# A change to a kernel

A Trainium2 kernel in Tile. Each change is traced through the code before it is run; then its result is given, and at the end why.

## The inputs

From the reference program:

~~~python
D_MODEL = 1024
BATCH = 1
SEQ = 512
DEPTH = 2
POOL_WINDOWS = (2, 4, 8, 16)
N_POOL_GROUPS = len(POOL_WINDOWS)
POOL_WIDTH = D_MODEL
POOL_GROUP = POOL_WIDTH // N_POOL_GROUPS
SSD_EXPAND = 2
SSD_INNER = SSD_EXPAND * D_MODEL
SSD_HEAD_DIM = 64
SSD_HEADS = SSD_INNER // SSD_HEAD_DIM
SSD_GROUPS = 4
SSD_HEADS_PER_GROUP = SSD_HEADS // SSD_GROUPS
SSD_STATE = 128
SSD_CONV = 5
SSD_CHUNK = 128
SSD_CONV_CH = SSD_INNER + 2 * SSD_GROUPS * SSD_STATE
N_BRANCHES = 2
D_FF = 2816
FFN_CONV = 3
ALPHA = (2 * DEPTH) ** 0.25
BETA = (8 * DEPTH) ** -0.25
LN_EPS = 1e-5
RMS_EPS = 1e-5
IN_SPLITS = (POOL_WIDTH, POOL_WIDTH + SSD_INNER, POOL_WIDTH + SSD_INNER + SSD_CONV_CH,
             POOL_WIDTH + SSD_INNER + SSD_CONV_CH + 2 * SSD_HEADS)
IN_COLS = IN_SPLITS[-1] + N_BRANCHES * D_MODEL
kernel_name = 'hybrid_pool_ssd_convffn_encoder'
_drawn_inputs = setup_inputs
def setup_inputs(seed: int = 0) -> dict:
    key = jax.random.key(seed)
    ks = jax.random.split(key, 21)
    nrm = lambda k, shp, sc: jax.random.normal(k, shp, jnp.float32) * sc
    L = DEPTH
    dt0 = jnp.exp(jax.random.uniform(ks[8], (L, 2, SSD_HEADS), jnp.float32,
                                     np.log(1e-3), np.log(1e-1)))
    return {
        'x': nrm(ks[0], (BATCH, SEQ, D_MODEL), 1.0),
        'w_in': nrm(ks[1], (L, D_MODEL, IN_COLS), D_MODEL ** -0.5),
        'pool_w': nrm(ks[2], (L, N_POOL_GROUPS, POOL_GROUP, POOL_GROUP), POOL_GROUP ** -0.5),
        'pool_scale': 1.0 + nrm(ks[3], (L, POOL_WIDTH), 0.02),
        'ssd_conv_w': nrm(ks[4], (L, SSD_CONV, SSD_CONV_CH), SSD_CONV ** -0.5),
        'ssd_conv_b': nrm(ks[5], (L, SSD_CONV_CH), 0.02),
        'a_log': jnp.log(jax.random.uniform(ks[6], (L, 2, SSD_HEADS), jnp.float32, 1.0, 16.0)),
        'dt_bias': dt0 + jnp.log(-jnp.expm1(-dt0)),
        'd_skip': 1.0 + nrm(ks[7], (L, SSD_HEADS), 0.02),
        'ssd_norm_g': 1.0 + nrm(ks[9], (L, SSD_INNER), 0.02),
        'w_ssd_proj': nrm(ks[10], (L, SSD_INNER, D_MODEL), SSD_INNER ** -0.5),
        'w_out': nrm(ks[11], (L, D_MODEL, D_MODEL), BETA * D_MODEL ** -0.5),
        'ln1_g': 1.0 + nrm(ks[12], (L, D_MODEL), 0.02),
        'ln1_b': nrm(ks[13], (L, D_MODEL), 0.02),
        'w_up': nrm(ks[14], (L, D_MODEL, 2 * D_FF), D_MODEL ** -0.5),
        'ffn_conv_w': nrm(ks[15], (L, FFN_CONV, 2 * D_FF), FFN_CONV ** -0.5),
        'ffn_conv_b': nrm(ks[16], (L, 2 * D_FF), 0.02),
        'w_down': nrm(ks[17], (L, D_FF, D_MODEL), BETA * D_FF ** -0.5),
        'ln2_g': 1.0 + nrm(ks[18], (L, D_MODEL), 0.02),
        'ln2_b': nrm(ks[19], (L, D_MODEL), 0.02),
    }
def setup_inputs(seed=0):
    import zlib
    import numpy as np
    out = dict(_drawn_inputs(seed))
    spreads = {}
    factors = {'pool_scale': 8.0,
     'ssd_conv_b': 6.519,
     'd_skip': 8.0,
     'ssd_norm_g': 8.0,
     'ffn_conv_b': 6.077}
    for name, (base, spread) in spreads.items():
        noise = np.random.default_rng([zlib.crc32(name.encode()), seed]).standard_normal(out[name].shape)
        drawn = base * np.exp(spread * noise) if base else spread * noise
        out[name] = __import__('jax').numpy.asarray(drawn.astype(out[name].dtype))
    for name, factor in factors.items():
        out[name] = (out[name] * factor).astype(out[name].dtype)
    return out
~~~

## The kernel

This version passes the check below. Parts that the changes do not touch are left out, as marked.

~~~python
from contextlib import ExitStack, nullcontext
from functools import partial
import concourse.bass as bass
import concourse.tile as tile
from concourse import mybir
from concourse.masks import make_identity
from concourse._compat import with_exitstack
F32 = mybir.dt.float32
F32R = mybir.dt.float32r
I32 = mybir.dt.int32
AF = mybir.ActivationFunctionType
ALU = mybir.AluOpType
PSUM = bass.MemoryType.PSUM
DRAM = bass.MemoryType.DRAM
P = 128
T = 512
D = 1024
KD = D // P
NCH = T // P
NL = 2
DFF = 2816
KF = DFF // P
ALPHA = (2 * NL) ** 0.25
EPS = 1e-5
WINDOWS = (2, 4, 8, 16)
OFF_Z = 1024
OFF_X = 3072
OFF_B = 5120
OFF_C = 5632
OFF_DT = 6144
OFF_G0 = 6208
OFF_G1 = 7232
NEG = -1.0e30
class WeightStream:
    def __init__(self, nc, tc, pool, plan, ahead, raw_bufs, bufs):
        self.nc, self.tc, self.pool = nc, tc, pool
        self.plan = plan
        self.subs = [(i, j) for i, r in enumerate(plan) for j in r["order"]]
        self.ahead = ahead
        self.raw_bufs, self.bufs = raw_bufs, bufs
        self.raw = {}
        self.done = {}
        self.next_raw = 0
        self.next_sub = 0
        self.pos = 0
        self.seq = []
        self.extra = {}
    def set_order(self, seq):
        self.seq = seq
    def _load(self, i):
        r = self.plan[i]
        raw = self.pool.tile([P, 2048], F32, tag="wraw", name=f"wraw{i}", bufs=self.raw_bufs)
        off = 0
        for src in r["srcs"]:
            _, a, b = src.shape
            self.nc.sync.dma_start(
                raw[:, off : off + a * b].rearrange("p (a b) -> p a b", a=a), src
            )
            off += a * b
        self.raw[i] = raw
    def load(self, n):
        while self.next_raw < n:
            self._load(self.next_raw)
            self.next_raw += 1
    def _split(self, s):
        i, view = self.seq[s]
        self.load(i + 1)
        src = view(self.raw[i])
        _, a, b = src.shape
        if s in self.extra:
            pool, bufs = self.extra[s]
        else:
            pool, bufs = self.pool, self.bufs
        h = pool.tile([P, 1024], F32R, tag="wh", name=f"wh{s}", bufs=bufs)
        l = pool.tile([P, 1024], F32R, tag="wl", name=f"wl{s}", bufs=bufs)
# ... lines 76 to 80 left out
    def fill(self, n):
        with self.tc.high_priority():
            while self.next_sub < min(n, len(self.seq)):
                self._split(self.next_sub)
                self.next_sub += 1
    def get(self, ahead=None):
        self.fill(self.pos + 1 + (self.ahead if ahead is None else ahead))
        r = self.done.pop(self.pos)
        self.pos += 1
        return r
class Job:
    def __init__(self, gen, ready):
        self.gen, self.ready, self.done = gen, ready, False
class Background:
    def __init__(self):
        self.jobs = []
        self.now = 0
    def spawn(self, gen, delay=0):
        job = Job(gen, self.now + delay)
        self.jobs.append(job)
        return job
    def tick(self):
        self.now += 1
        for job in list(self.jobs):
            if job.ready > self.now:
                continue
            try:
                wait = next(job.gen)
            except StopIteration:
                job.done = True
                self.jobs.remove(job)
                continue
            if wait:
                job.ready = self.now + wait
                return
    def finish(self, job):
        while not job.done:
            self.tick()
def weight_plan(l, w_in, pool_w, w_ssd_proj, w_out, w_up, w_down):
    raws, seq = [], []
    def rows(w, k0, k1, c0, c1):
        return w[l, k0 * P : k1 * P, c0:c1].rearrange("(k p) c -> p k c", p=P)
    def add(srcs, views):
        i = len(raws)
        raws.append({"srcs": srcs, "order": range(len(views))})
        return [(i, v) for v in views]
    def shaped(off, a, b):
        return lambda r: r[:, off : off + a * b].rearrange("p (a b) -> p a b", a=a)
    def cols(off, a, b, b0, b1):
        return lambda r: r[:, off : off + a * b].rearrange("p (a b) -> p a b", a=a)[:, :, b0:b1]
    def pair(w, c0):
        return add([rows(w, 0, KD, c0, c0 + 256)],
                   [cols(0, KD, 256, 0, 128), cols(0, KD, 256, 128, 256)])
    def ktiles(w, k0, k1, c0, n):
        return add([rows(w, k0, k1, c0, c0 + n)],
                   [shaped((k - k0) * n, 1024 // n, n) for k in range(k0, k1, 1024 // n)])
    def ssdp(g):
        r = []
        for half in range(2):
            c0 = half * 512
            r += add([rows(w_ssd_proj, 4 * g, 4 * g + 4, c0, c0 + 512)],
                     [cols(0, 4, 512, 0, 256), cols(0, 4, 512, 256, 512)])
        return r
    def bc(g):
        return add([rows(w_in, 0, KD, OFF_B + g * P, OFF_B + (g + 1) * P),
                    rows(w_in, 0, KD, OFF_C + g * P, OFF_C + (g + 1) * P)],
                   [shaped(0, KD, P), shaped(KD * P, KD, P)])
    def unit(u):
        return pair(w_in, OFF_X + 256 * u) + ktiles(w_in, 0, KD, OFF_Z + 256 * u, 256)
    def pooled(g):
        r = pair(w_in, 256 * g)
        r += pair(w_in, OFF_G0 + 256 * g)
        r += add([pool_w[l, g].rearrange("(k p) c -> p k c", p=P)], [shaped(0, 2, 256)])
        return r
    def gated(g):
        return pair(w_in, OFF_G1 + 256 * g)
    def tokens(w, kn):
        r = []
        for half in range(2):
            for k in range(0, kn, 4):
                r += ktiles(w, k, min(k + 4, kn), half * 512, 512)
        return r
    seq += add([rows(w_in, 0, KD, OFF_DT, OFF_DT + 64)], [shaped(0, KD, 64)])
    for g in range(4):
        seq += bc(g) + unit(2 * g) + unit(2 * g + 1)
        if g == 1:
            seq += pooled(0)
        if g > 0:
            seq += ssdp(g - 1)
    seq += pooled(1) + gated(0) + ssdp(3) + gated(1)
    for g in (2, 3):
        seq += pooled(g) + gated(g)
    seq += tokens(w_out, KD)
    for j in range(0, KF, 2):
        a = pair(w_up, j * P)
        b = pair(w_up, DFF + j * P)
        seq += [a[0], b[0], a[1], b[1]]
    seq += tokens(w_down, KF)
    return raws, seq
@with_exitstack
def tile_hybrid_pool_ssd_convffn_encoder(
    ctx: ExitStack,
    tc: tile.TileContext,
    x: bass.AP,
    w_in: bass.AP,
    pool_w: bass.AP,
    pool_scale: bass.AP,
# ... lines 188 to 204 left out
):
# ... lines 206 to 208 left out
    base = ctx.enter_context(tc.tile_pool(name="base", bufs=1))
    psa = ctx.enter_context(tc.tile_pool(name="psa", bufs=4, space=PSUM))
    psb = ctx.enter_context(tc.tile_pool(name="psb", bufs=4, space=PSUM))
    dram = ctx.enter_context(tc.tile_pool(name="dram", bufs=1, space=DRAM))
    def bank_a(name):
        return psa.tile([P, 512], F32, tag="a", name=name)
    def bank_b(name):
        return psb.tile([P, 512], F32, tag="b", name=name)
    ident = base.tile([P, P], F32, name="ident")
    make_identity(nc, ident)
    ones = base.tile([P, P], F32, name="ones")
    nc.gpsimd.memset(ones, 1.0)
    def triangle(name, pattern_step, channel, base_value):
        t = base.tile([P, P], F32, name=name)
        nc.gpsimd.affine_select(
            out=t, in_=ones, pattern=[[pattern_step, P]], compare_op=ALU.is_ge, fill=0.0,
            base=base_value, channel_multiplier=channel,
        )
        return t
    tri_f = triangle("tri_f", 1, -1, 0)
    tri_b = triangle("tri_b", -1, 1, 0)
    after = triangle("after", -1, 1, -1)
    before = triangle("before", 1, -1, -1)
    ctx.enter_context(tc.manual_schedule(engines={mybir.EngineType.PE}))
    raws, seq = [], []
# ... lines 234 to 237 left out
    wpool = ctx.enter_context(tc.tile_pool(name="wpool", bufs=1))
    ws = WeightStream(nc, tc, wpool, raws, 2, 2, 3)
    ws.set_order(seq)
    xts = {}
    def new_xt(tag):
        xts["h"] = base.tile([P, KD, T], F32R, tag="xth", name=f"xth{tag}")
        xts["l"] = base.tile([P, KD, T], F32R, tag="xtl", name=f"xtl{tag}")
    def mm3(ps, ah, al, bh, bl, first, last):
        nc.tensor.matmul(ps, lhsT=ah, rhs=bh, start=first, stop=False)
        nc.tensor.matmul(ps, lhsT=ah, rhs=bl, start=False, stop=False)
        nc.tensor.matmul(ps, lhsT=al, rhs=bh, start=False, stop=last)
    def transpose_x(c, k0, xc, tag):
        ps = bank_b(f"xtp{tag}_{c}_{k0}")
# ... lines 251 to 262 left out
    def queue_transposes(c, xc, tag):
        for k0 in (0, 4):
            xq.append(partial(transpose_x, c, k0, xc, tag))
    def param_rows(name, srcs):
        t = small.tile([P, P], F32, tag=name, name=f"{name}c")
        o = 0
        for s in srcs:
            nc.gpsimd.dma_start(t[o : o + s.shape[0], :], s)
            o += s.shape[0]
        return t, o
    def columns(tn):
        t, n = tn
        ps = bank_b("colp")
        nc.tensor.transpose(ps[:, :n], t[:n, :], ident[:n, :n])
        nc.vector.tensor_copy(t[:, :n], ps[:, :n])
    small = ctx.enter_context(tc.tile_pool(name="small", bufs=1))
    acd = [dram.tile([64, T], F32, name=f"acd{l}") for l in range(NL)]
    xsp = dram.tile([T, D], F32, name="xsp")
    bg = Background()
    xq = []
    def feature_tiles(name, n):
        tiles = []
        for i in range(n):
            wh, wl = ws.get()
            ps = bank_a(f"{name}{i}")
            for k in range(KD):
                mm3(ps[: wh.shape[2], :], wh[:, k, :], wl[:, k, :], xts["h"][:, k, :],
                    xts["l"][:, k, :], k == 0, k == KD - 1)
                if k % 2:
                    bg.tick()
            tiles.append(ps)
        return tiles
    def first_tiles(name, n, fresh=False):
        tiles = [bank_a(f"{name}{i}") for i in range(n)]
        def transpose_to(left):
            while len(xq) > left:
                done = xq.pop(0)()
            return done
        got = [ws.get(0)] if fresh else []
# ... lines 302 to 305 left out
        for t0, before in (
            (0, {(0, n - 1): 4, (1, n - 2): 2, (1, n - 1): 1}), (256, {(0, n - 1): 0})
        ):
# ... lines 309 to 319 left out
    def conv(dst, ps, taps, bias):
        mid = len(taps) // 2
        nc.scalar.activation(dst, ps, AF.Identity, bias=bias, scale=taps[mid])
        for j, tap in enumerate(taps):
            s = j - mid
            if s == 0:
                continue
            o0, o1 = max(0, -s), T - max(0, s)
            nc.vector.scalar_tensor_tensor(
                dst[:, o0:o1], ps[:, o0 + s : o1 + s], tap, dst[:, o0:o1],
                op0=ALU.mult, op1=ALU.add,
            )
    def rsqrt(pool, v, name):
        n = v.shape[1]
        i = pool.tile([P, n], I32, tag="rsi", name=f"rsi{name}", bufs=2)
        t = pool.tile([P, n], F32, tag="rst", name=f"rst{name}", bufs=2)
        nc.vector.tensor_scalar(i, v.bitcast(I32), 1, None, op0=ALU.arith_shift_right)
        nc.vector.tensor_scalar(i, i, -1.0, float(0x5F3759DF), op0=ALU.mult, op1=ALU.add)
        y = i.bitcast(F32)
        for _ in range(3):
            nc.vector.tensor_tensor(t, y, y, op=ALU.mult)
            nc.vector.scalar_tensor_tensor(t, t, -0.5, v, op0=ALU.mult, op1=ALU.mult)
            nc.vector.scalar_tensor_tensor(y, t, 1.5, y, op0=ALU.add, op1=ALU.mult)
        return y
    def token_projection(l, name, src_h, src_l, kn, xcs, lnp, gt, bt, finish, final=False):
        sts = []
        for c in range(NCH):
            n = 4 if final and c == NCH - 1 else 2
            sts.append(lnp.tile([P, n, 6], F32, tag=f"st{c}", name=f"st{name}{c}"))
        eps = lnp.tile([P, 1], F32, tag="eps", name=f"eps{name}")
        nc.vector.memset(eps, EPS)
        warm = lnp.tile([P, 1], F32, tag="warm", name=f"warm{name}")
        def root(c, mv):
            v = mv[:, 1:2]
            r = lnp.tile([P, 3], F32, tag="root", name=f"root{name}{c}", bufs=2)
            y, t = r[:, 0:1], r[:, 1:2]
            nc.scalar.activation(t, v, AF.Sqrt, bias=eps)
            nc.vector.reciprocal(y, t)
            nc.vector.tensor_scalar(v, v, EPS, y, op0=ALU.add, op1=ALU.mult)
            nc.vector.tensor_scalar(t, v, y, -0.5, op0=ALU.mult, op1=ALU.mult)
            nc.vector.scalar_tensor_tensor(y, t, 1.5, y, op0=ALU.add, op1=ALU.mult)
            return y
        def pieces(half, c):
            if final and half == 1 and c == NCH - 1:
                return [slice(0, 256), slice(256, 512)]
            return [slice(0, 512)]
        def project(half, c, k, wh, wl, cols=None):
            s = slice(c * P, (c + 1) * P)
            for p in cols or pieces(half, c):
                ps = banks[c] if p.start == 0 else extra_bank
                mm3(ps[:, p], src_h[k][:, s], src_l[k][:, s], wh[:, p], wl[:, p],
                    k == 0, k == kn - 1)
        def residual(c, half, cols, ps):
            c0, c1 = half * 512 + cols.start, half * 512 + cols.stop
            xs = xcs[c][:, c0:c1]
            nc.vector.scalar_tensor_tensor(
                xs, xs, ALPHA, ps[:, cols], op0=ALU.mult, op1=ALU.add
            )
            n = D // sts[c].shape[1]
            for o in range(c0, c1, n):
                nc.vector.bn_stats(sts[c][:, o // n, :], xcs[c][:, o : o + n])
# ... lines 381 to 384 left out
        for half in range(2):
# ... lines 386 to 398 left out
            for c in range(NCH):
# ... lines 400 to 414 left out
                with tc.high_priority():
                    xc = xcs[c]
                    mv = lnp.tile([P, 2], F32, tag="mv", name=f"mv{name}{c}", bufs=2)
# ... lines 418 to 438 left out
    xip = xin_ctx.enter_context(tc.tile_pool(name="xip", bufs=1, side="right"))
    with tc.high_priority():
        for c in range(NCH):
            xc = xip.tile([P, D], F32, tag=f"x{c}", name=f"xi{c}")
# ... lines 443 to 446 left out
    edge = base.tile([P, 4, 2, 8], F32, name="edge")
    for gi, w in enumerate(WINDOWS):
        half = w // 2
        for t in range(half):
            nc.gpsimd.memset(edge[:, gi, 0, t : t + 1], 1.0 / (t + half))
            nc.gpsimd.memset(edge[:, gi, 1, t : t + 1], 1.0 / (w - t))
    for l in range(NL):
        fw = ffn_conv_w[l].rearrange("j (t p) -> (j t) p", p=P)
# ... lines 455 to 462 left out
        pcw, pcb, pf0, pf1 = [t for t, _ in prows]
        dtb = small.tile([P, 64], F32, tag="dtb", name=f"dtb{l}")
        nc.gpsimd.dma_start(dtb, dt_bias[l].rearrange("d h -> (d h)").partition_broadcast(P))
        nea = small.tile([P, 64], F32, tag="nea", name=f"nea{l}")
        nc.gpsimd.dma_start(nea, a_log[l].rearrange("d h -> (d h)").partition_broadcast(P))
        dsk = small.tile([P, 32], F32, tag="dsk", name=f"dsk{l}")
        nc.gpsimd.dma_start(dsk, d_skip[l].partition_broadcast(P))
        def xbc_taps(ft):
            return [pcw[:, j * 24 + ft : j * 24 + ft + 1] for j in range(5)]
        def xbc_bias(ft):
            return pcb[:, ft : ft + 1]
        mix = ExitStack()
        accp = mix.enter_context(tc.tile_pool(name=f"accp{l}", bufs=1))
        acc = accp.tile([P, KD, T], F32, name=f"acc{l}")
        dt_ctx = ExitStack()
        ssd_ctx = ExitStack()
        sp = ssd_ctx.enter_context(tc.tile_pool(name=f"sp{l}", bufs=1))
        def conv_silu(ps, ft, name, tag="cv", bufs=2):
            cv = sp.tile([P, T], F32, tag=tag, name=name, bufs=bufs)
            conv(cv, ps, xbc_taps(ft), xbc_bias(ft))
            nc.scalar.activation(cv, cv, AF.Silu)
            return cv
        def transpose_tokens(src, name):
            ps = bank_b(name)
            for c in range(NCH):
                nc.tensor.transpose(
                    ps[:, c * P : (c + 1) * P], src[:, c * P : (c + 1) * P], ident
                )
            return ps.rearrange("p (c n) -> p c n", c=NCH)
        grp = {}
        def make_bc(g, tiles):
            bt = conv_silu(tiles[0], 16 + g, f"bt{l}_{g}")
            ct = sp.tile([P, T], F32, tag="ct", name=f"ct{l}_{g}", bufs=2)
            conv(ct, tiles[1], xbc_taps(20 + g), xbc_bias(20 + g))
            nc.scalar.activation(ct, ct, AF.Silu)
            return bg.spawn(bc_job(g, bt, ct), 10)
        def bc_job(g, bt, ct):
            btok = sp.tile([P, NCH, P], F32, tag="btok", name=f"btok{l}_{g}", bufs=2)
            nc.scalar.copy(btok, transpose_tokens(bt, f"btp{l}_{g}"))
            yield 1
            ps = bank_b(f"scp{l}_{g}")
            for c in range(NCH):
                s = slice(c * P, (c + 1) * P)
                nc.tensor.matmul(ps[:, s], lhsT=bt[:, s], rhs=ct[:, s], start=True, stop=True)
            sct = sp.tile([P, T], F32, tag="sct", name=f"sct{l}_{g}", bufs=2)
            nc.scalar.copy(sct, ps)
            yield 1
            grp[g] = (ct, btok, sct)
        dts = {}
        def dt_job(ps):
            raw = dtp.tile([64, T], F32, tag="dtraw", name=f"dtraw{l}")
# ... lines 514 to 521 left out
            def t(name, keep=False):
                if keep:
                    return small.tile(shp, F32, tag=name, name=f"{name}{l}")
                return dtp.tile(shp, F32, tag=name, name=f"{name}{l}")
            v = t("dtv")
            nc.vector.tensor_tensor(
                v, pt[:, :256].rearrange("p (c h) -> p c h", c=NCH),
                dtb[:, None, :].broadcast_to(shp), op=ALU.add,
            )
            e = t("dte")
            nc.vector.scalar_tensor_tensor(e, v, -1.0, v, op0=ALU.mult, op1=ALU.min)
            nc.scalar.activation(e, e, AF.Exp)
            den = t("dtd")
            nc.vector.tensor_scalar(den, e, 2.0, None, op0=ALU.add)
            nc.vector.reciprocal(den, den)
            s = t("dts")
# ... lines 538 to 542 left out
            for n in (13, 11, 9, 7, 5, 3):
                nc.vector.scalar_tensor_tensor(
                    p, p, 1.0 / n, q, op0=ALU.add, op1=ALU.mult
                )
            nc.vector.scalar_tensor_tensor(p, p, 1.0, s, op0=ALU.add, op1=ALU.mult)
# ... lines 548 to 562 left out
            rows = dtp.tile([64, T], F32, tag="acr", name=f"acr{l}")
# ... lines 564 to 571 left out
            pcv = pc[:, :256].rearrange("p (c h) -> p c h", c=NCH)
            ef = t("ef", True)
            nc.scalar.activation(ef, pcv, AF.Exp)
            lnd = t("lnd")
            nc.vector.tensor_scalar(lnd, dt, 1.0e-37, None, op0=ALU.max)
            nc.scalar.activation(lnd, lnd, AF.Ln)
            nac = t("nac", True)
            nc.vector.tensor_tensor(nac, lnd, pcv, op=ALU.subtract)
            yield 3
            pw = bank_b(f"wstp{l}")
            for d, tri in ((0, after), (1, before)):
                nc.tensor.matmul(
                    pw[:, d * 128 : (d + 1) * 128].rearrange("p (c h) -> p c h", c=NCH),
                    lhsT=tri, rhs=adt[:, :, d * 32 : (d + 1) * 32], start=True, stop=True,
                )
            wst = t("wst", True)
            nc.scalar.activation(
                wst.rearrange("p c (d h) -> p d c h", d=2),
# ... lines 590 to 594 left out
            nc.tensor.matmul(
                po[:, :256], lhsT=ones, rhs=adt.rearrange("p c h -> p (c h)"),
                start=True, stop=True,
            )
            pov = po[:, :256].rearrange("p (c h) -> p c h", c=NCH)
            tot = small.tile([P, 2, 2, 32], F32, tag="tot", name=f"tot{l}")
# ... lines 601 to 606 left out
        zst = {}
        def x_job(u, i, cv, xtok):
            nc.scalar.copy(
                xtok[:, :, i * P : (i + 1) * P], transpose_tokens(cv, f"xt{l}_{u}_{i}")
            )
            yield 1
        def unit(u):
            nm = f"{l}_{u}"
            xtok = sp.tile([P, NCH, 256], F32, tag="xtok", name=f"xtok{nm}", bufs=2)
            xjobs = []
            for i in range(2):
                (xps,) = feature_tiles(f"xp{nm}_{i}_", 1)
                cv = conv_silu(xps, 2 * u + i, f"xc{nm}_{i}")
                xjobs.append(bg.spawn(x_job(u, i, cv, xtok), 11))
            zs = sp.tile([P, NCH, 256], F32, tag="zs", name=f"zs{nm}", bufs=3)
            wz = [ws.get() for _ in range(2)]
            for cc in range(2):
                ps = bank_a(f"zp{nm}_{cc}")
                for ci in range(2):
                    c = 2 * cc + ci
                    s = slice(c * P, (c + 1) * P)
                    for k in range(KD):
                        wh, wl = wz[k // 4]
                        mm3(ps[:, ci * 256 : (ci + 1) * 256], xts["h"][:, k, s], xts["l"][:, k, s],
                            wh[:, k % 4, :], wl[:, k % 4, :], k == 0, k == KD - 1)
                        if k % 4 == 3:
                            bg.tick()
                nc.scalar.activation(
                    zs[:, 2 * cc : 2 * cc + 2, :],
                    ps.rearrange("p (c n) -> p c n", c=2), AF.Silu,
                )
            return bg.spawn(unit_job(u, xtok, zs, xjobs), 1)
        ytiles = {}
        heads_done = [0]
        def heads_job():
            while not dts:
                yield 0
            nac = dts["nac"]
            ms = {}
            def decay(h):
                m = sp.tile([P, 2, T], F32, tag="m", name=f"m{l}_{h}", bufs=3)
                nc.scalar.dma_start(
                    m, acd[l].rearrange("(d h) t -> d h t", d=2)[:, h, :].partition_broadcast(P)
                )
                for d in range(2):
                    mv = m[:, d].rearrange("p (c t) -> p c t", c=NCH)
                    nc.gpsimd.affine_select(
                        out=mv, in_=mv, pattern=[[0, NCH], [1 - 2 * d, P]],
                        compare_op=ALU.is_ge, fill=NEG, base=0, channel_multiplier=2 * d - 1,
                    )
                    for c in range(NCH):
                        mc = m[:, d, c * P : (c + 1) * P]
                        col = d * 32 + h
                        nc.scalar.activation(mc, mc, AF.Exp, bias=nac[:, c, col : col + 1])
                nc.vector.tensor_tensor(m[:, 0], m[:, 0], m[:, 1], op=ALU.add)
                ms[h] = (m, bg.now)
            for h in range(3):
                decay(h)
            for h in range(32):
                u, hh = h // 4, h % 4
                m, start = ms.pop(h)
                while u // 2 not in grp or u not in ytiles or bg.now < start + (6 if h else 7):
                    yield 0
                nc.vector.tensor_tensor(m[:, 0], m[:, 0], grp[u // 2][2], op=ALU.mult)
                yield 2
                xtok, y = ytiles[u]
                ps = bank_b(f"ydp{l}_{h}")
                for c in range(NCH):
                    for q in range(2):
                        t0 = c * P + q * 64
                        nc.tensor.matmul(
                            ps[q * 64 : (q + 1) * 64, c * 64 : (c + 1) * 64],
                            lhsT=m[:, 0, t0 : t0 + 64],
                            rhs=xtok[:, c, hh * 64 : (hh + 1) * 64], start=True, stop=True,
                        )
                yv = y[:, :, hh * 64 : (hh + 1) * 64]
                nc.vector.tensor_tensor(
                    yv, yv, ps[:, :256].rearrange("p (c q) -> p c q", c=NCH), op=ALU.add
                )
                heads_done[0] = h + 1
                if h + 3 < 32:
                    decay(h + 3)
                yield 1
        def unit_job(u, xtok, zs, xjobs):
            nm = f"{l}_{u}"
            g = u // 2
            while not (dts and g in grp and all(j.done for j in xjobs)):
                yield 0
            ct, btok, sct = grp[g]
            ef, nac, wst, tot = dts["ef"], dts["nac"], dts["wst"], dts["tot"]
            def hb(tile_, c0, c1, d, h0=4 * u, nh=4):
                return tile_[:, c0:c1, d * 32 + h0 : d * 32 + h0 + nh][:, :, :, None].broadcast_to(
                    [P, c1 - c0, nh, 64]
                )
            def h4(ap):
                return ap.rearrange("p c (h q) -> p c h q", q=64)
            xw = sp.tile([P, 2, 3, 256], F32, tag="xw", name=f"xw{nm}")
            for d in range(2):
                nc.gpsimd.tensor_tensor(
                    h4(xw[:, d]), h4(xtok[:, d : d + 3, :]), hb(wst, d, d + 3, d), op=ALU.mult
                )
            while u and u - 1 not in zst:
                yield 0
            y = sp.tile([P, NCH, 256], F32, tag="y", name=f"y{nm}")
            nc.gpsimd.tensor_tensor(
                h4(y), h4(xtok),
                dsk[:, None, 4 * u : 4 * u + 4][:, :, :, None].broadcast_to([P, NCH, 4, 64]),
                op=ALU.mult,
            )
            ytiles[u] = (xtok, y)
            yield 4
            st = {}
            for i in range(1, 4):
                ps = bank_b(f"stp{nm}_{i}")
                for d, c in ((0, i - 1), (1, 4 - i)):
                    nc.tensor.matmul(
                        ps[:, d * 256 : (d + 1) * 256], lhsT=btok[:, c, :],
                        rhs=xw[:, d, c - d, :], start=True, stop=True,
                    )
                s_new = sp.tile([P, 512], F32, tag="st", name=f"s{nm}_{i}", bufs=3)
                if i == 1:
                    nc.scalar.copy(s_new, ps)
                else:
                    nc.gpsimd.tensor_tensor(
                        s_new.rearrange("p (d h q) -> p d h q", d=2, q=64),
# ... lines 732 to 735 left out
                    )
                    nc.vector.tensor_tensor(s_new, s_new, ps, op=ALU.add)
                st[i] = s_new
                yield 1
            yield 4
            for c in (1, 2, 0, 3):
                ps = bank_b(f"yop{nm}_{c}")
                yo = sp.tile([P, 2, 256], F32, tag="yo", name=f"yo{nm}_{c}", bufs=2)
                for d in range(2):
                    i = c if d == 0 else 3 - c
                    if i == 0:
                        continue
                    nc.tensor.matmul(
                        ps[:, d * 256 : (d + 1) * 256], lhsT=ct[:, c * P : (c + 1) * P],
                        rhs=st[i][:, d * 256 : (d + 1) * 256], start=True, stop=True,
                    )
                d0, d1 = (1 if c == 0 else 0), (1 if c == 3 else 2)
                efv = ef[:, c, :].rearrange("p (d h) -> p d h", d=2)
                nc.vector.tensor_tensor(
# ... lines 755 to 757 left out
                        [P, d1 - d0, 4, 64]),
                    op=ALU.mult,
                )
                for d in range(d0, d1):
                    nc.gpsimd.tensor_tensor(y[:, c, :], y[:, c, :], yo[:, d, :], op=ALU.add)
                yield 1
            while heads_done[0] < 4 * u + 4:
                yield 0
            nc.vector.tensor_tensor(zs, zs, y, op=ALU.mult)
            zst[u] = zs
            if u % 2:
                yield from norm(g, *new_yt(g))
        def norm(g, yth, ytl):
            ss = sp.tile([P, NCH, 2], F32, tag="ss", name=f"ss{l}_{g}", bufs=2)
            for i in range(2):
                for c in range(NCH):
                    sq = sp.tile([P, 256], F32, tag="yo", name=f"sq{l}_{g}_{i}_{c}", bufs=2)
# ... lines 775 to 777 left out
            rs = sp.tile([P, NCH], F32, tag="rs", name=f"rs{l}_{g}", bufs=2)
            nc.vector.tensor_tensor(rs, ss[:, :, 0], ss[:, :, 1], op=ALU.add)
            nc.vector.tensor_scalar(rs, rs, 1.0 / 512.0, EPS, op0=ALU.mult, op1=ALU.add)
            rs = rsqrt(sp, rs, f"{l}_{g}")
            for i in range(2):
                zs = zst[2 * g + i]
                for c in range(NCH):
                    nc.vector.tensor_scalar(
                        zs[:, c, :], zs[:, c, :], rs[:, c : c + 1], None, op0=ALU.mult
                    )
            yield 12
            for i in range(2):
                zs = zst[2 * g + i]
                for j in range(2):
                    f = 2 * i + j
                    ps = bank_b(f"ytp{l}_{g}_{f}")
                    for c in range(NCH):
                        nc.tensor.transpose(
                            ps[:, c * P : (c + 1) * P], zs[:, c, j * P : (j + 1) * P], ident
                        )
                    gc = 24 + 4 * g + f
# ... lines 799 to 804 left out
        def ssd_project(g, yth, ytl):
            for j2 in range(4):
                wh, wl = ws.get()
                for ji in range(2):
                    j = 2 * j2 + ji
                    ps = bank_a(f"spp{l}_{g}_{j}")
                    for k in range(4):
                        s = slice(ji * P, (ji + 1) * P)
                        mm3(ps, wh[:, k, s], wl[:, k, s], yth[:, k, :], ytl[:, k, :],
                            k == 0, k == 3)
                        if k % 2:
                            bg.tick()
                    if g == 0:
                        nc.scalar.copy(acc[:, j, :], ps)
                    else:
                        nc.vector.tensor_tensor(acc[:, j, :], acc[:, j, :], ps, op=ALU.add)
        yts = {}
        def new_yt(g):
            pool = accp
            yts[g] = (
                pool.tile([P, 4, T], F32R, tag="yth", name=f"yth{l}_{g}"),
                pool.tile([P, 4, T], F32R, tag="ytl", name=f"ytl{l}_{g}"),
            )
            return yts[g]
        def pooling(g):
            w = WINDOWS[g]
            half = w // 2
            ups = feature_tiles(f"up{l}_{g}_", 2)
            ph, pl = [], []
            for i in range(2):
                nm = f"{l}_{g}_{i}"
                u = pp.tile([P, T + 16], F32, tag="u", name=f"u{nm}", bufs=1)
                nc.vector.memset(u[:, 0:8], 0.0)
                nc.vector.memset(u[:, T + 8 : T + 16], 0.0)
                nc.scalar.copy(u[:, 8 : T + 8], ups[i])
                s = pp.tile([P, T + 16], F32, tag="us", name=f"us{nm}", bufs=1)
                src, n, span = u, T + 16, 1
                while span < w:
                    n -= span
                    nc.vector.tensor_tensor(s[:, :n], src[:, :n], src[:, span : span + n], op=ALU.add)
                    src, span = s, span * 2
                win = s[:, 8 - half : 8 - half + T]
                pd = pp.tile([P, T], F32, tag="pd", name=f"pd{nm}", bufs=1)
                uc = u[:, 8 : T + 8]
                nc.vector.scalar_tensor_tensor(
                    pd, win, 1.0 / w, uc, op0=ALU.mult, op1=ALU.subtract
                )
                for e, t0 in ((0, 0), (1, T - half)):
                    nc.vector.tensor_tensor(
                        pd[:, t0 : t0 + half], win[:, t0 : t0 + half], edge[:, g, e, :half],
                        op=ALU.mult,
                    )
                    nc.vector.tensor_tensor(
                        pd[:, t0 : t0 + half], pd[:, t0 : t0 + half], uc[:, t0 : t0 + half],
                        op=ALU.subtract,
                    )
                h = pp.tile([P, T], F32R, tag="ph", name=f"ph{nm}", bufs=2)
                lo = pp.tile([P, T], F32R, tag="pl", name=f"pl{nm}", bufs=2)
                nc.scalar.copy(h, pd)
                nc.vector.tensor_tensor(lo, pd, h, op=ALU.subtract)
                ph.append(h)
                pl.append(lo)
            gp = []
            for j in range(2):
                (gps,) = feature_tiles(f"g0p{l}_{g}_{j}", 1)
                t = pp.tile([P, T], F32, tag="gp", name=f"gp{l}_{g}_{j}", bufs=4)
                nc.scalar.activation(t, gps, AF.Sigmoid)
                gp.append(t)
            wh, wl = ws.get()
            pps = []
            for j in range(2):
                ps = bank_a(f"pop{l}_{g}_{j}")
                for k in range(2):
                    s = slice(j * P, (j + 1) * P)
                    mm3(ps, wh[:, k, s], wl[:, k, s], ph[k], pl[k], k == 0, k == 1)
                bg.tick()
                pps.append(ps)
            for j in range(2):
                pc = 40 + 2 * g + j
# ... lines 884 to 887 left out
        def gate1(g):
            g1 = []
            for j in range(2):
                (gps,) = feature_tiles(f"g1p{l}_{g}_{j}", 1)
                t = pp.tile([P, T], F32, tag="g1", name=f"g1{l}_{g}_{j}", bufs=2)
                nc.scalar.activation(t, gps, AF.Sigmoid)
                g1.append(t)
            return g1
        ujobs = []
        for g in range(4):
            if g == 0:
# ... lines 899 to 901 left out
                if l == 0:
                    xin_ctx.close()
                else:
                    xctx.close()
                dtp = dt_ctx.enter_context(
                    tc.tile_pool(name=f"dtp{l}", bufs=1, side="right"))
                dt_ready = bg.spawn(dt_job(t3[0]))
                bg.spawn(heads_job())
                bg.tick()
                make_bc(0, t3[1:])
            else:
                make_bc(g, feature_tiles(f"bc{l}_{g}_", 2))
            ujobs.append(unit(2 * g))
            ujobs.append(unit(2 * g + 1))
            if g == 0:
                bg.finish(dt_ready)
                pp_ctx = ExitStack()
                pp = pp_ctx.enter_context(tc.tile_pool(name=f"pp{l}", bufs=1, side="right"))
            if g == 1:
                p0 = pooling(0)
            if g > 0:
                bg.finish(ujobs[2 * g - 1])
                ssd_project(g - 1, *yts[g - 1])
        mh, ml = [], []
        def merge(g, gp, g1):
            for i in range(2):
                j = 2 * g + i
                nc.gpsimd.tensor_tensor(g1[i], g1[i], acc[:, j, :], op=ALU.mult)
                nc.vector.tensor_tensor(g1[i], g1[i], gp[i], op=ALU.add)
                h = mp.tile([P, T], F32R, tag=f"mh{j}", name=f"mh{l}_{j}")
                lo = mp.tile([P, T], F32R, tag=f"ml{j}", name=f"ml{l}_{j}")
                nc.scalar.copy(h, g1[i])
                nc.vector.tensor_tensor(lo, g1[i], h, op=ALU.subtract)
                mh.append(h)
                ml.append(lo)
        p1 = pooling(1)
        g10 = gate1(0)
        bg.finish(ujobs[7])
        ssd_ctx.close()
        mp = mix.enter_context(tc.tile_pool(name=f"mp{l}", bufs=1))
# ... lines 942 to 949 left out
        xp = xctx.enter_context(tc.tile_pool(name=f"xp{l}", bufs=1, side="right"))
        xcs = []
        xsrc = x_in if l == 0 else xsp
        for c in range(NCH):
            xc = xp.tile([P, D], F32, tag=f"x{c}", name=f"x{l}_{c}")
            nc.gpsimd.dma_start(xc, xsrc[c * P : (c + 1) * P, :])
            xcs.append(xc)
        def bcast(pool, name, src):
            t = pool.tile([P, D], F32, tag=name, name=f"{name}{l}")
            nc.gpsimd.dma_start(t, src.partition_broadcast(P))
            return t
        g1t, b1t = bcast(mp, "lng", ln1_g[l]), bcast(mp, "lnb", ln1_b[l])
# ... lines 962 to 968 left out
        fp = ffn.enter_context(tc.tile_pool(name=f"fp{l}", bufs=1))
        ft_ctx = ExitStack()
        ft = ft_ctx.enter_context(tc.tile_pool(name=f"ft{l}", bufs=2))
        ah, al = [], []
        def ffn_taps(i):
            r = [pf0[:, i : i + 1], pf0[:, 44 + i : 45 + i], pf1[:, i : i + 1]]
            return r, pf1[:, 44 + i : 45 + i]
        first = first_tiles(f"fu{l}_", 3)
        for j in range(KF):
# ... lines 978 to 985 left out
            cg = ft.tile([P, T], F32, tag="cg", name=f"cg{l}_{j}")
            cv = ft.tile([P, T], F32, tag="cvv", name=f"cvv{l}_{j}")
# ... lines 988 to 991 left out
            h = fp.tile([P, T], F32R, tag=f"ah{j}", name=f"ah{l}_{j}")
            lo = fp.tile([P, T], F32R, tag=f"al{j}", name=f"al{l}_{j}")
# ... lines 994 to 998 left out
        lnp = ffn.enter_context(tc.tile_pool(name=f"lnp{l}", bufs=1))
# ... lines 1000 to 1002 left out
        def finish(c, xc):
            rows = slice(c * P, (c + 1) * P)
            if l == NL - 1:
                nc.sync.dma_start(y_out[rows, :512], xc[:, :512])
                q = nc.scalar if c == NCH - 1 else nc.sync
                q.dma_start(y_out[rows, 512:], xc[:, 512:])
            else:
                nc.sync.dma_start(xsp[rows, :], xc)
                queue_transposes(c, xc, f"f{l}")
# ... lines 1012 to 1014 left out
_INS = ['x', 'w_in', 'pool_w', 'pool_scale', 'ssd_conv_w', 'ssd_conv_b', 'a_log', 'dt_bias',
        'd_skip', 'ssd_norm_g', 'w_ssd_proj', 'w_out', 'ln1_g', 'ln1_b', 'w_up', 'ffn_conv_w',
        'ffn_conv_b', 'w_down', 'ln2_g', 'ln2_b']
_OUTS = [((1, 512, 1024), 'float32')]
def kernel(**inputs):
# ... lines 1020 to 1026 left out
    for name in _INS:
        a = _np.ascontiguousarray(inputs[name])
        arrays[f"in_{name}_dram"] = a
        args.append(nc.dram_tensor(f"in_{name}_dram", a.shape, _mybir.dt.from_np(a.dtype), kind="ExternalInput").ap())
    for i, (shape, dtype) in enumerate(_OUTS):
        dt = _mybir.dt.from_np(_np.dtype(dtype))
        args.append(nc.dram_tensor(f"out_{i}_dram", shape, dt, kind="ExternalOutput").ap())
# ... lines 1034 to 1036 left out
    got = tuple(r.results[0][f"out_{i}_dram"] for i in range(len(_OUTS)))
    return got[0]
~~~

## The check

Each version is built for the chip and then run in the instruction-level simulator with its race detector on. The run must end, and the outputs must be finite and agree with the reference within bounds. A version can fail by a data race, a semaphore race, a deadlock, NaN or inf, wrong values, a read of memory that it has not written, or a refusal by the build. The simulator fills memory that was never written with NaN and refuses most reads of bytes that still belong to an earlier tile. Tile gives a tile its slot at its first write; tiles of one tag take their slots in the order in which the code first writes them, while other ready work may be reordered; a deadlock over slots is found when the kernel is built.

## Change 1, to the kernel above

~~~diff
--- before.py
+++ after.py
@@ -145,8 +145,10 @@
         return add([rows(w_in, 0, KD, OFF_B + g * P, OFF_B + (g + 1) * P),
                     rows(w_in, 0, KD, OFF_C + g * P, OFF_C + (g + 1) * P)],
                    [shaped(0, KD, P), shaped(KD * P, KD, P)])
-    def unit(u):
-        return pair(w_in, OFF_X + 256 * u) + ktiles(w_in, 0, KD, OFF_Z + 256 * u, 256)
+    def xunit(u):
+        return pair(w_in, OFF_X + 256 * u)
+    def zgroup(g):
+        return [s for k in (0, 4) for s in ktiles(w_in, k, k + 4, OFF_Z + 512 * g, 512)]
     def pooled(g):
         r = pair(w_in, 256 * g)
         r += pair(w_in, OFF_G0 + 256 * g)
@@ -162,7 +164,7 @@
         return r
     seq += add([rows(w_in, 0, KD, OFF_DT, OFF_DT + 64)], [shaped(0, KD, 64)])
     for g in range(4):
-        seq += bc(g) + unit(2 * g) + unit(2 * g + 1)
+        seq += bc(g) + xunit(2 * g) + zgroup(g) + xunit(2 * g + 1)
         if g == 1:
             seq += pooled(0)
         if g > 0:
@@ -495,7 +497,7 @@
             ct = sp.tile([P, T], F32, tag="ct", name=f"ct{l}_{g}", bufs=2)
             conv(ct, tiles[1], xbc_taps(20 + g), xbc_bias(20 + g))
             nc.scalar.activation(ct, ct, AF.Silu)
-            return bg.spawn(bc_job(g, bt, ct), 10)
+            return bg.spawn(bc_job(g, bt, ct), 8)
         def bc_job(g, bt, ct):
             btok = sp.tile([P, NCH, P], F32, tag="btok", name=f"btok{l}_{g}", bufs=2)
             nc.scalar.copy(btok, transpose_tokens(bt, f"btp{l}_{g}"))
@@ -610,7 +612,8 @@
                 xtok[:, :, i * P : (i + 1) * P], transpose_tokens(cv, f"xt{l}_{u}_{i}")
             )
             yield 1
-        def unit(u):
+        zs_of = {}
+        def x_unit(u):
             nm = f"{l}_{u}"
             xtok = sp.tile([P, NCH, 256], F32, tag="xtok", name=f"xtok{nm}", bufs=2)
             xjobs = []
@@ -618,24 +621,31 @@
                 (xps,) = feature_tiles(f"xp{nm}_{i}_", 1)
                 cv = conv_silu(xps, 2 * u + i, f"xc{nm}_{i}")
                 xjobs.append(bg.spawn(x_job(u, i, cv, xtok), 11))
-            zs = sp.tile([P, NCH, 256], F32, tag="zs", name=f"zs{nm}", bufs=3)
-            wz = [ws.get() for _ in range(2)]
-            for cc in range(2):
-                ps = bank_a(f"zp{nm}_{cc}")
-                for ci in range(2):
-                    c = 2 * cc + ci
-                    s = slice(c * P, (c + 1) * P)
-                    for k in range(KD):
-                        wh, wl = wz[k // 4]
-                        mm3(ps[:, ci * 256 : (ci + 1) * 256], xts["h"][:, k, s], xts["l"][:, k, s],
-                            wh[:, k % 4, :], wl[:, k % 4, :], k == 0, k == KD - 1)
-                        if k % 4 == 3:
+            return bg.spawn(unit_job(u, xtok, xjobs), 1)
+        def z_group(g):
+            zg = sp.tile([P, NCH, 512], F32, tag="zs", name=f"zs{l}_{g}", bufs=2)
+            banks = [bank_a(f"zp{l}_{g}_{c}") for c in range(NCH)]
+            def product(c, k, wh, wl, kk):
+                s = slice(c * P, (c + 1) * P)
+                mm3(banks[c], xts["h"][:, k, s], xts["l"][:, k, s],
+                    wh[:, kk, :], wl[:, kk, :], k == 0, k == KD - 1)
+            for b in range(2):
+                wh, wl = ws.get()
+                for kk in range(2):
+                    for c in range(NCH):
+                        product(c, 2 * b + kk, wh, wl, kk)
+                        if c % 2:
                             bg.tick()
-                nc.scalar.activation(
-                    zs[:, 2 * cc : 2 * cc + 2, :],
-                    ps.rearrange("p (c n) -> p c n", c=2), AF.Silu,
-                )
-            return bg.spawn(unit_job(u, xtok, zs, xjobs), 1)
+            got = [ws.get(1) for _ in range(2)]
+            for c in range(NCH):
+                for b in range(2):
+                    wh, wl = got[b]
+                    for kk in range(2):
+                        product(c, 4 + 2 * b + kk, wh, wl, kk)
+                    bg.tick()
+                nc.scalar.activation(zg[:, c, :], banks[c], AF.Silu)
+            for i in range(2):
+                zs_of[2 * g + i] = zg[:, :, i * 256 : (i + 1) * 256]
         ytiles = {}
         heads_done = [0]
         def heads_job():
@@ -644,21 +654,20 @@
             nac = dts["nac"]
             ms = {}
             def decay(h):
-                m = sp.tile([P, 2, T], F32, tag="m", name=f"m{l}_{h}", bufs=3)
-                nc.scalar.dma_start(
-                    m, acd[l].rearrange("(d h) t -> d h t", d=2)[:, h, :].partition_broadcast(P)
-                )
-                for d in range(2):
-                    mv = m[:, d].rearrange("p (c t) -> p c t", c=NCH)
+                m = sp.tile([P, T], F32, tag="m", name=f"m{l}_{h}", bufs=3)
+                mb = sp.tile([P, T], F32, tag="mb", name=f"mb{l}_{h}", bufs=2)
+                for d, t in enumerate((m, mb)):
+                    col = d * 32 + h
+                    nc.scalar.dma_start(t, acd[l][col : col + 1, :].partition_broadcast(P))
+                    mv = t.rearrange("p (c t) -> p c t", c=NCH)
                     nc.gpsimd.affine_select(
                         out=mv, in_=mv, pattern=[[0, NCH], [1 - 2 * d, P]],
                         compare_op=ALU.is_ge, fill=NEG, base=0, channel_multiplier=2 * d - 1,
                     )
                     for c in range(NCH):
-                        mc = m[:, d, c * P : (c + 1) * P]
-                        col = d * 32 + h
+                        mc = t[:, c * P : (c + 1) * P]
                         nc.scalar.activation(mc, mc, AF.Exp, bias=nac[:, c, col : col + 1])
-                nc.vector.tensor_tensor(m[:, 0], m[:, 0], m[:, 1], op=ALU.add)
+                nc.vector.tensor_tensor(m, m, mb, op=ALU.add)
                 ms[h] = (m, bg.now)
             for h in range(3):
                 decay(h)
@@ -667,7 +676,7 @@
                 m, start = ms.pop(h)
                 while u // 2 not in grp or u not in ytiles or bg.now < start + (6 if h else 7):
                     yield 0
-                nc.vector.tensor_tensor(m[:, 0], m[:, 0], grp[u // 2][2], op=ALU.mult)
+                nc.vector.tensor_tensor(m, m, grp[u // 2][2], op=ALU.mult)
                 yield 2
                 xtok, y = ytiles[u]
                 ps = bank_b(f"ydp{l}_{h}")
@@ -676,7 +685,7 @@
                         t0 = c * P + q * 64
                         nc.tensor.matmul(
                             ps[q * 64 : (q + 1) * 64, c * 64 : (c + 1) * 64],
-                            lhsT=m[:, 0, t0 : t0 + 64],
+                            lhsT=m[:, t0 : t0 + 64],
                             rhs=xtok[:, c, hh * 64 : (hh + 1) * 64], start=True, stop=True,
                         )
                 yv = y[:, :, hh * 64 : (hh + 1) * 64]
@@ -687,7 +696,7 @@
                 if h + 3 < 32:
                     decay(h + 3)
                 yield 1
-        def unit_job(u, xtok, zs, xjobs):
+        def unit_job(u, xtok, xjobs):
             nm = f"{l}_{u}"
             g = u // 2
             while not (dts and g in grp and all(j.done for j in xjobs)):
@@ -761,8 +770,9 @@
                 for d in range(d0, d1):
                     nc.gpsimd.tensor_tensor(y[:, c, :], y[:, c, :], yo[:, d, :], op=ALU.add)
                 yield 1
-            while heads_done[0] < 4 * u + 4:
+            while heads_done[0] < 4 * u + 4 or u not in zs_of:
                 yield 0
+            zs = zs_of[u]
             nc.vector.tensor_tensor(zs, zs, y, op=ALU.mult)
             zst[u] = zs
             if u % 2:
@@ -843,19 +853,20 @@
                     n -= span
                     nc.vector.tensor_tensor(s[:, :n], src[:, :n], src[:, span : span + n], op=ALU.add)
                     src, span = s, span * 2
-                win = s[:, 8 - half : 8 - half + T]
-                pd = pp.tile([P, T], F32, tag="pd", name=f"pd{nm}", bufs=1)
+                win = pd = s[:, 8 - half : 8 - half + T]
+                ends = pp.tile([P, 2, 8], F32, tag="ends", name=f"ends{nm}", bufs=1)
                 uc = u[:, 8 : T + 8]
+                for e, t0 in ((0, 0), (1, T - half)):
+                    nc.vector.tensor_tensor(
+                        ends[:, e, :half], win[:, t0 : t0 + half], edge[:, g, e, :half],
+                        op=ALU.mult,
+                    )
                 nc.vector.scalar_tensor_tensor(
                     pd, win, 1.0 / w, uc, op0=ALU.mult, op1=ALU.subtract
                 )
                 for e, t0 in ((0, 0), (1, T - half)):
                     nc.vector.tensor_tensor(
-                        pd[:, t0 : t0 + half], win[:, t0 : t0 + half], edge[:, g, e, :half],
-                        op=ALU.mult,
-                    )
-                    nc.vector.tensor_tensor(
-                        pd[:, t0 : t0 + half], pd[:, t0 : t0 + half], uc[:, t0 : t0 + half],
+                        pd[:, t0 : t0 + half], ends[:, e, :half], uc[:, t0 : t0 + half],
                         op=ALU.subtract,
                     )
                 h = pp.tile([P, T], F32R, tag="ph", name=f"ph{nm}", bufs=2)
@@ -911,8 +922,9 @@
                 make_bc(0, t3[1:])
             else:
                 make_bc(g, feature_tiles(f"bc{l}_{g}_", 2))
-            ujobs.append(unit(2 * g))
-            ujobs.append(unit(2 * g + 1))
+            ujobs.append(x_unit(2 * g))
+            z_group(g)
+            ujobs.append(x_unit(2 * g + 1))
             if g == 0:
                 bg.finish(dt_ready)
                 pp_ctx = ExitStack()
~~~

### Trace

1. Hunks in order.
   - `weight_plan`: `unit` becomes `xunit` and `zgroup`; the sequence is reordered.
   - `make_bc`: the spawn delay goes from 10 to 8.
   - `x_unit`/`z_group`: tag `zs` becomes [P,4,512] with bufs 2, and four `a` banks are open at once.
   - `decay`: `m` is [P,T] with bufs 3, and a new tag `mb` has bufs 2.
   - `heads_job`: uses the flat `m`.
   - `unit_job`: takes `zs` from `zs_of`.
   - `pooling`: `pd` aliases `s`, and a new tag `ends` appears.
   - Driver: x_unit(2g), z_group(g), x_unit(2g+1).

2. Weight order. `zgroup` makes two raws of 4×512 = 2048 columns, each with two views of [2,512]. That is four subs, so a group still has 2+4+2 = 8 subs and four raws. `z_group` calls `ws.get()` twice and `ws.get(1)` twice, and the k indices are 0,1 / 2,3 / 4,5 / 6,7, matching the views. The get at p+1 fills through p+3, whose slot comes from sub p, already read. The last get fills p+4 into the slot of p+1, also read. Order and slots agree.

3. Decay. `acd[l][col : col + 1, :]` with `col = d * 32 + h` names the same row as the old `(d h)` view. Both `m` and `mb` are fully written by DMA before `affine_select`. The `mb` slot is free after the add in the same call. Closed.

4. Pooling. `ends` takes the products from `win` before `pd` overwrites it in place at identical offsets. The final subtraction reads `ends[:, e, :half]`, which was written, and half ≤ 8. Closed by the order of the statements and Tile's dependency tracking.

5. Space. `zs` goes from 3×4 to 2×8 KiB (+4), `m`+`mb` from 12 to 10 KiB (−2), `pd` −2 KiB, `ends` +64 bytes. `sp` grows 2 KiB while `pp` shrinks by nearly as much. The full total cannot be formed from the printed lines.

6. Banks in `z_group`. Tag `a` has 4 slots, and all four z banks are open together. Before them in group g come two bc banks, xp(2g)_0 and xp(2g)_1. The fourth z bank can therefore be written only when xp(2g)_1 is released, which means after its `conv`. Question: can that `conv` always run before `zp_3` on TensorE?

7. That `conv` writes a `cv` tile with bufs=2. The order in the tag is bt(g), xc(2g,0), xc(2g,1). The third needs the release of bt(g), because xc(2g,0) is read only by an `x_job` delayed 11 ticks. Release of bt(g) needs all its readers, the last being the `scp` matmul in the second step of `bc_job`. TensorE is in `manual_schedule`, so it keeps code order. Hence the `scp` matmul must be emitted before the first product into bank 3.

8. Ticks available. Let make_bc(g) occur at tick S. x_unit(2g) gives ticks S+1..S+8. `z_group` emits c=0, c=1, then tick S+9, then c=2 and c=3. So `bc_job` must take its first step at S+8 and its second at S+9, two consecutive ticks with no slack. For g=0 this is possible if `dt_job`, ahead of it in the list, is silent then; part of `dt_job` is left out.

9. Group 1. `tick` ends with `if wait: ... return`, so only one yielding job runs per tick, in list order. `heads_job` and the units of group 0 stand ahead of bc1. An active head yields 2 and then 1: steps at t, t+2, t+3, t+5, and so on. While heads run, free ticks never come in consecutive pairs.

10. Numbers, with make_bc(0) at tick 0. x_unit(0) takes 1–8, z_group(0) 9–24, x_unit(1) 25–32, the bc1 features 33–40 if `dt_job` is already done. bc1 is ready at 48 and must run at 48 and 49. With `dts` early, unit 0 sets `ytiles` near 21, and heads 0–3 run at 22, 24, 25, 27, 28, 30, 31, 33.
   - Unit 0 takes 26, 29, 32 for states, 34 for its `yield 4`, and 38–41 for `yo`; it ends at 42.
   - x_job(1,0) runs at 42 and x_job(1,1) at 43.
   - unit 1 sets `ytiles[1]` at 44 and is ready again at 48.
   - Head 4 steps at 45 and 47, head 5 at 48. Tick 49 goes to unit 1's first state.

   So bc1 gets neither tick.

11. Does another end time of `dt_job` rescue it? Let `dts` appear at D.
   - If D is past 32, `bg.finish(dt_ready)` holds bc1 until D: its two ticks are D+16 and D+17. The first head waits for `start + 7`, then the heads step at D+7, D+9, D+10, D+12, D+13, D+15, D+16. Tick D+16 is taken.
   - For D in the twenties, unit 0 finishes near D+21. The two delayed x_jobs, then unit 1's `yield 4`, then heads 4 and 5 follow at once. With D=26: x_jobs at 47 and 48, unit 1 at 49. With D=24: x_jobs at 45 and 46, unit 1 at 47, head 4 at 48. With D=28: unit 0's `yo` steps at 47 and 48.

   In each tried case bc1 misses one of the ticks. The hidden yields of `dt_job` move the numbers but do not clear the pair.

12. Consequence in group 1. TensorE reaches the first product into `zp1_3` with the `scp1` matmul still behind it. `zp1_3` waits for the bank of xp2_1; that bank waits for its `conv`; the `conv` waits for a `cv` slot; that slot waits for bt1's readers, which sit behind `zp1_3` on TensorE. This is a cycle. Other `a` banks cannot help, as the other three hold `zp1_0..2`, unfinished until k = 7.

13. Why the earlier order does not meet this: one z bank was open at a time and was freed by its own Silu, so bc1 had many more ticks before a bank was needed that hung on `cv`. The new order removes that slack and the delay of 8 recovers it only for an idle background.

14. `unit_job` waits on `u not in zs_of`. zs_of is set at the end of z_group(g), before `bg.finish`, so this wait closes. The `zs` slot of group g−2 is released after `norm`, which the `bg.finish(ujobs[2 * g - 1])` of the iteration before drives to completion. Closed.

15. Weighing. Arithmetic, weight order, decay and pooling hold. The slot cycle between tags `a` and `cv` through TensorE's fixed order is met in group 1 of layer 0, possibly in group 0, and Tile would find it while building. The forecast is a deadlock; the remaining doubt is the unseen yields in `dt_job`.

Verdict before the run: it deadlocks (chance of passing: 14 in 100).

### Result

The version deadlocked.

~~~text
DeadlockException: Deadlock detected!
Tile pcwc_8009 (needed by I-8010, InstDMACopy from kernel.py::272) is waiting for a slot of tag 'pcw' of pool 'small' (bufs=1); all of that tag's slots are held by pcwc_141.
Tile pcbc_8011 (needed by I-8012, InstDMACopy from kernel.py::272) is waiting for a slot of tag 'pcb' of pool 'small' (bufs=1); all of that tag's slots are held by pcbc_143.
Tile pf0c_8015 (needed by I-8016, InstDMACopy from kernel.py::272) is waiting for a slot of tag 'pf0' of pool 'small' (bufs=1); all of that tag's slots are held by pf0c_147.
Tile pf1c_8017 (needed by I-8018, InstDMACopy from kernel.py::272) is waiting for a slot of tag 'pf1' of pool 'small' (bufs=1); all of that tag's slots are held by pf1c_149.
Tile dsk1_8024 (needed by I-8025, InstDMACopy from kernel.py::471) is waiting for a slot of tag 'dsk' of pool 'small' (bufs=1); all of that tag's slots are held by dsk0_156.
Tile u0_0_1_1809 (needed by I-1810, InstMemset from kernel.py::847) is waiting for a slot of tag 'u' of pool 'pp0' (bufs=1); all of that tag's slots are held by u0_0_0_1793.
Tile wraw11_1484 (needed by I-1485, InstDMACopy from kernel.py::56) is waiting for a slot of tag 'wraw' of pool 'wpool' (bufs=2); all of that tag's slots are held by wraw10_1359, wraw9_1194.
Tile wh18_1266 (needed by I-1268, InstTensorCopy from kernel.py::78) is waiting for a slot of tag 'wh' of pool 'wpool' (bufs=3); all of that tag's slots are held by wh15_1052, wh16_1134, wh17_1196.
Tile xc0_2_1_1182 (needed by I-1183, InstActivation from kernel.py::324) is waiting for a slot of tag 'cv' of pool 'sp0' (bufs=2); all of that tag's slots are held by bt0_1_1035, xc0_2_0_1127.
Tile m0_7_1229 (needed by I-1231, InstDMACopy from kernel.py::661) is waiting for a slot of tag 'm' of pool 'sp0' (bufs=3); all of that tag's slots are held by m0_4_949, m0_5_1009, m0_6_1086.
[cut]
~~~

## Trying a fix

Step 12 found this cycle. Tile `xc0_2_1` waits for tag `cv` (bufs=2), held by `bt0_1` and `xc0_2_0`; the missing release is the `scp` read of `bt0_1`, queued behind bank 3's products. `u`, `wraw`, `wh` and the `small` tags likely queue downstream; the message is cut.

~~~diff
--- before.py
+++ after.py
@@ -920,8 +920,9 @@
                 bg.spawn(heads_job())
                 bg.tick()
-                make_bc(0, t3[1:])
+                bc_done = make_bc(0, t3[1:])
             else:
-                make_bc(g, feature_tiles(f"bc{l}_{g}_", 2))
+                bc_done = make_bc(g, feature_tiles(f"bc{l}_{g}_", 2))
             ujobs.append(x_unit(2 * g))
+            bg.finish(bc_done)
             z_group(g)
             ujobs.append(x_unit(2 * g + 1))
~~~

Both steps of `bc_job` are now emitted before any z product in every group, so bt can be released and the `conv` of xp(2g)_1 can free the fourth bank. The job waits on no generator state, so the loop ends. No tile grows. The remaining risk is the extra ticks, which shift `dt_job`, heads and units against the `b` banks. A pass is more likely than not. Chance of passing: 76 in 100.

The patched version passed the check.

The run confirms that emitting `bc_job` before `z_group` removes the deadlock and that no fault it hid stops the check; the patched version was not run on a chip. The patch cures the fault, but it drains the job before bank 0 where bank 3 was the limit. It gives up interleaving `bc_job` with z products, and the drain also moves other jobs. "likely queue downstream" was a guess at links partly in left-out lines.

## Why change 1 failed

The rule comes from the tag counts, the fixed order on PE and the return in `tick`. When all slots of a tag are open at once and PE keeps code order, any PE instruction that the release of the bank due next waits for, directly or through another tag, must be emitted before that bank's first product. A spawn delay sets only the earliest tick and promises none. In the passing kernel one z bank was open at a time and was freed by its own Silu, so no z bank needed the one that the second x tile held.

On a chip. The build stops while the instructions are being ordered, so no program exists and nothing reaches a chip.

The trace in hindsight. The trace reached the real cause. Steps 6 to 8 decided it, and they hold: four "a" banks, the `cv` tag of two, and no slack at S+8 and S+9. Steps 10 and 11 rested on a guess at when the left-out `dt_job` ends. In the message `m0_6_1086` is numbered after `bt0_1_1035`, so head 3 likely finished after `make_bc(1)`. That fits an end in the low or middle twenties, nearer the cases of step 11 than the early one of step 10. Step 15 left group 0 open; the reported cycle is in group 1, and the patched version drains the job in both.

To carry over. When a change opens every slot of a PSUM tag at once on an engine kept in code order, list which earlier tile must free each bank, follow that release through the other tags, and count whether the background job holding the last reader is certain to be emitted before the bank's first write.
